# A change to a kernel

A Trainium2 kernel in raw Bass. Each change is traced through the code before it is run; then its result is given, and at the end why.

## The inputs

From the reference program:

~~~python
D_MODEL = 1024
BATCH = 1
SEQ = 1024
DEPTH = 2
DEC_BATCH = 8
DEC_SEQ = 8
PAST_LEN = 2048
PAGE_SIZE = 128
N_EVEN = (DEPTH + 1) // 2
N_ODD = DEPTH // 2
HEAD_DIM = 64
NSA_HEADS = 8
NSA_KV_HEADS = 2
NSA_GROUP = NSA_HEADS // NSA_KV_HEADS
CMP_BLOCK = 64
SEL_BLOCK = CMP_BLOCK
CMP_HIDDEN = 64
SEL_TOPK = 16
NSA_WINDOW = 512
SEL_FORCE = 1.0e4
SSM_HEADS = 8
SSM_HEAD_DIM = 64
SSM_D_INNER = SSM_HEADS * SSM_HEAD_DIM
SSM_GROUPS = 2
SSM_STATE = 128
SSM_CONV = 4
SSM_CHUNK = 128
SSM_CONV_DIM = SSM_D_INNER + 2 * SSM_GROUPS * SSM_STATE
SWA_HEADS = 16
SWA_KV_HEADS = 2
SWA_GROUP = SWA_HEADS // SWA_KV_HEADS
SWA_WINDOW = 128
FFN_HIDDEN = -(-8 * D_MODEL // (3 * 256)) * 256
Q_BLK = 128
RMS_EPS = 1e-6
NSA_WIDTH = NSA_HEADS * HEAD_DIM
NSA_KV_WIDTH = 2 * NSA_KV_HEADS * HEAD_DIM
EVEN_SPLITS = (NSA_WIDTH, NSA_KV_WIDTH, NSA_KV_WIDTH, NSA_KV_WIDTH, 3 * NSA_HEADS, SSM_D_INNER, SSM_CONV_DIM, SSM_HEADS)
EVEN_PROJ = sum(EVEN_SPLITS)
F32 = jnp.float32
~~~

The reference program's inputs, by name, type and shape:

~~~text
x_prompt: float32 [1, 1024, 1024]
x_sample: float32 [8, 8, 1024]
cache_nsa_cmp_kv: float32 [1, 160, 128, 2, 2, 64]
cache_nsa_slc_kv: float32 [1, 160, 128, 2, 2, 64]
state_nsa_win_kv: float32 [1, 8, 512, 2, 2, 64]
state_ssm: float32 [1, 8, 8, 64, 128]
state_ssm_conv: float32 [1, 8, 3, 1024]
state_swa_kv: float32 [1, 8, 128, 2, 2, 64]
page_table: int32 [8, 16]
norm_mix: float32 [2, 1024]
norm_ffn: float32 [2, 1024]
norm_final: float32 [1024]
w_in_even: float32 [1, 1024, 2848]
w_out_even: float32 [1, 1024, 1024]
cmp_pe_k: float32 [1, 64, 64]
cmp_w1_k: float32 [1, 64, 64, 64]
cmp_w2_k: float32 [1, 64, 64]
cmp_pe_v: float32 [1, 64, 64]
cmp_w1_v: float32 [1, 64, 64, 64]
cmp_w2_v: float32 [1, 64, 64]
ssm_conv_w: float32 [1, 4, 1024]
ssm_conv_b: float32 [1, 1024]
ssm_dt_bias: float32 [1, 8]
ssm_a_log: float32 [1, 8]
ssm_d: float32 [1, 8]
ssm_norm: float32 [1, 512]
w_in_odd: float32 [1, 1024, 1280]
w_out_odd: float32 [1, 1024, 1024]
swa_sinks: float32 [1, 16]
w_gate_up: float32 [2, 1024, 5632]
w_down: float32 [2, 2816, 1024]
~~~

## The kernel

This version passes the check below. Parts that the changes do not touch are left out, as marked.

~~~python
from contextlib import ExitStack
import numpy as np
import concourse.bass as bass
from concourse import mybir
F32 = mybir.dt.float32
F32R = mybir.dt.float32r
I32 = mybir.dt.int32
ALU = mybir.AluOpType
ACT = mybir.ActivationFunctionType
AX_X = mybir.AxisListType.X
P = 128
HALF = 64
D_MODEL = 1024
KC = D_MODEL // P
SEQ = 1024
# ... lines 16 to 19 left out
PT = SEQ // P
# ... lines 21 to 25 left out
HD = 64
G = 2
R0 = 4
R1 = 8
BLK = 64
NCB = PAST // BLK
PCB = SEQ // BLK
# ... lines 33 to 69 left out
END = {name: 4 * (n + 1) for n, name in enumerate(STAGES)}
def slopes(n):
    return 2.0 ** (-8.0 * np.arange(1, n + 1) / n)
def constants():
# ... lines 74 to 86 left out
    tc = np.arange(PT)[None, :, None] * P + p[:, None, None] - ((np.arange(PCB) + 1) * BLK - 1)[None, None]
    c["bias_cmp"] = np.stack([np.where(tc >= 0, -s0[g * R0 + r] * tc, NEG)
                              for r in range(R0) for g in range(G)], 2)
    hh = p // PCB
# ... lines 91 to 93 left out
    c["dec_off"] = sl[:, None] * np.arange(BLK)[None]
    c["dec_blk"] = -sl[:, None] * (PAST + t[:, None] - BLK * np.arange(NCB)[None])
    dw = WIN0 + t[:, None] - np.arange(WIN0)[None]
    c["dec_win"] = np.where(dw <= WIN0, -sl[:, None] * dw, NEG)
    c["dec_cmp"] = -sl[:, None] * (PAST + t[:, None] - ((np.arange(NCB) + 1) * BLK - 1)[None])
# ... lines 99 to 103 left out
    row = 32 * np.arange(NB // 2)[:, None] + 16 * b2[None] + 8 * g[None] + t[None]
# ... lines 105 to 127 left out
INPUTS = ["x_prompt", "x_sample", "cache_nsa_cmp_kv", "cache_nsa_slc_kv", "state_nsa_win_kv", "state_ssm",
          "state_ssm_conv", "state_swa_kv", "page_table", "norm_mix", "norm_ffn", "norm_final", "w_in_even",
          "w_out_even", "cmp_pe_k", "cmp_w1_k", "cmp_w2_k", "cmp_pe_v", "cmp_w1_v", "cmp_w2_v", "ssm_conv_w",
# ... lines 131 to 142 left out
        self.engine, self.sem, self.n = engine, sem, 0
# ... lines 144 to 147 left out
def build(nc, d, const):
    ctx = ExitStack()
    with ctx:
# ... lines 151 to 153 left out
        def sem(name):
            if name not in sems:
                sems[name] = ctx.enter_context(nc.semaphore(name))
            return sems[name]
# ... lines 158 to 174 left out
        def at(start, *shape, parts=P):
            size = int(np.prod(shape))
            v = arena[0:parts, start:start + size]
            if len(shape) == 2:
                v = v.rearrange("p (a b) -> p a b", a=shape[0])
            if len(shape) == 3:
                v = v.rearrange("p (a b c) -> p a b c", a=shape[0], b=shape[1])
            if len(shape) == 4:
                v = v.rearrange("p (a b c e) -> p a b c e", a=shape[0], b=shape[1], c=shape[2])
            return v
# ... lines 185 to 213 left out
        w2 = sb("w2", [P, 2, HD])
# ... lines 215 to 225 left out
        ps = ctx.enter_context(nc.psum_tensor("ps", [P, 8, 512], F32))
# ... lines 227 to 265 left out
        def out_panel0(m):
            src = d["w_out_even"][0]
            def pieces(w):
                n = slice(m * WCOL, (m + 1) * WCOL)
# ... lines 270 to 273 left out
        def out_panel1(m):
            src = d["w_out_odd"][0]
            def pieces(w):
                n = slice(m * WCOL, (m + 1) * WCOL)
# ... lines 278 to 304 left out
        def totals(pieces, slots):
            total, out = [0] * slots, []
            for n, p in enumerate(pieces):
# ... lines 308 to 330 left out
                self.panel += 1
                self.e.wait_ge(w_ready[n % SLOTS], w_count[n])
                return wp[n % SLOTS] if n else w_kv0
            def free_panel(self, semaphore, value):
                panel_done.append((semaphore, value))
            def unit_start(self, s):
                if self.seen[s]:
                    self.e.wait_ge(unit_free[s], self.seen[s])
                self.seen[s] += 1
            def pass_unit(self, s, n=1):
                self.seen[s] += n
            def unit_wait(self, s):
                self.seen[s] += 1
                self.e.wait_ge(unit_ready[s], self.seen[s])
        def gain(kind, l=0):
            return {"mix": KC * l, "ffn": 2 * KC + KC * l, "final": 4 * KC, "ssm": 5 * KC}[kind]
# ... lines 347 to 353 stand in the diff
        ROWS = (1 + PT + 80, 48)
        xg = [at(o, m + SHIFT, 256) for o, m in zip((kv0, kv0 + 2176), ROWS)]
        cmp_raw = at(0, PT, 256)
        xraw = at(31488, KC, T)
# ... lines 358 to 364 stand in the diff
        sinkx = at(40320, 1, P, parts=1)[:, 0]
        cmp_new = at(41600, 1, 256, parts=TS)[:, 0]
        spare = rstd[:].rearrange("p a b -> p (a b)")[:, 4 * NT * SH:]
        hid = [spare[:, 0:4 * ROWS[0]].rearrange("p (k n) -> p k n", k=2), at(0, 2, 2 * ROWS[1])]
        vcT = [spare[:, 4 * ROWS[0]:4 * ROWS[0] + 2 * BATCH[0][1]], at(256, 1, 2 * (BATCH[1][1] - BATCH[1][0]))[:, 0]]
        pe_hid = cst[:, 712:714]
        acc = [at(kv0 + k * T, T, 1)[:, :, 0] for k in range(2)]
        causal, causal8 = cst[:, 0:128], cst[0:TS, 128:192]
        own_seq, last_tok = cst[0:TS, 192:200], cst[0:TS, 200:264]
        conv_pack = cst[:, 264:264 + XC * 27].rearrange("p (c k) -> p c k", c=XC)
        kcp, vcp = cst[:, 480:480 + PCB], cst[:, 496:624]
        adt = cst[:, 624:624 + NT * SH].rearrange("p (i h) -> p i h", h=SH)
        dt_bias, a_exp = cst[:, 696:704], cst[:, 704:712]
        soft = [rstd[:].rearrange("p a b -> p (a b)")[:, k * NT * SH:(k + 1) * NT * SH].rearrange("p (i h) -> p i h", h=SH)
                for k in range(4)]
        tail = xbc[:, :, XS0:].rearrange("p c (b t) -> p c b t", b=NB)
# ... lines 381 to 390 left out
        loads = {
# ... lines 392 to 401 left out
            "w2_in": [(w2[0:HD, 0], d["cmp_w2_k"][0]), (w2[HD:, 0], d["cmp_w2_k"][0]),
                      (w2[0:HD, 1], d["cmp_w2_v"][0]), (w2[HD:, 1], d["cmp_w2_v"][0])],
            "pe_in": [(xg[0][b * BLK:(b + 1) * BLK, 1 + PT, kv * P + g * HD:kv * P + (g + 1) * HD], d[n][0])
                      for kv, n in enumerate(("cmp_pe_k", "cmp_pe_v")) for b in range(2) for g in range(G)],
# ... lines 406 to 413 left out
        def load(e, name, after=None):
# ... lines 415 to 428 left out
        def toks(i):
            return slice(i * P, i * P + tile_n(i))
        rs_flat = rstd[:].rearrange("p a b -> p (a b)")[:, 0:T]
        PIECES = [("kv", m, i) for m in range(3) for i in range(NT)]
        for kind, units in (("x", XC), ("q", R0), ("z", R0)):
            PIECES += [(kind, u, j) for u in range(units) for j in range(len(SPLIT))]
        FIRST = {kind: [p[0] for p in PIECES].index(kind) for kind in ("kv", "x", "q", "z")}
        def piece_bank(p):
            return 4 + p % 4 if p < FIRST["q"] else 6 + p % 2
        def by_act(p):
            kind, _, i = PIECES[p]
            return kind in "xqz" or kind == "kv" and i % 2 == 0
# ... lines 441 to 454 left out
        class Pieces:
# ... lines 456 to 460 left out
            def one(self):
# ... lines 462 to 465 left out
                if kind in "xqz" and u % 2 == 0 and i == 0 or kind == "kv" and i == 0:
# ... lines 467 to 470 left out
                for k in range(KC):
                    if kind == "kv":
# ... lines 473 to 480 left out
                if kind in "xqz" and u % 2 == 1 and i == len(SPLIT) - 1 or kind == "kv" and i == NT - 1:
                    self.E.free_panel(sem("piece"), p + 1)
        class Evict:
            def __init__(self, e, act):
                self.e, self.act, self.n = e, act, 0
            def __call__(self, count=1):
                for _ in range(count):
# ... lines 488 to 498 left out
                    if kind == "kv":
# ... lines 500 to 513 left out
        def front_pe(pe, E):
# ... lines 515 to 556 left out
            for q in range(W1_CHUNKS):
# ... lines 558 to 569 left out
            piece(4)
            values_pe(pe, 0)
            piece(5)
            step_wait(pe, "dve", "blocks0")
            pe.wait_ge(sem("rows_laid"), 2)
            for q in range(W1_CHUNKS, 2 * W1_CHUNKS):
                hidden_pe(pe, q)
                piece(HIDDEN_PIECES[q - W1_CHUNKS])
            piece(1)
            keys_pe(pe, 1)
            piece(1)
            values_pe(pe, 1)
            step_wait(pe, "dve", "packed")
            for c in range(XC):
                mm = nc.tensor.transpose(ps[0:27, 4 + c // 4, (c % 4) * P:(c % 4 + 1) * P], conv_pack[:, c], ident[:])
            mm.then_inc(sem("front_pe"), 1)
# ... lines 586 to 613 stand in the diff
        def values_pe(pe, batch):
            first, last = BATCH[batch]
            step_wait(pe, "dve", f"keys{batch}")
            for s in range((last - first) // NPAGE):
                mm = nc.tensor.transpose(ps[0:NCB, 2 + s // 4, (s % 4) * P:(s % 4 + 1) * P],
                                         vcT[batch][:, s * NCB:(s + 1) * NCB], ident[:])
            mm.then_inc(sem("front_pe"), 1)
        def front_dve(dve, E):
            v, ch = nc.vector, E.chain
            v.memset(eps_c[:], EPS)
            v.memset(ones[:], 1.0).then_inc(sem("front_dve"), 1)
            v.memset(gd[:, PT], 0.0)
            def setup():
                loaded(dve, "setup_in")
                v.tensor_copy(sinkx.rearrange("p (h t) -> p h t", t=DL),
                              row40[0:1, 0:16].unsqueeze(2).to_broadcast([1, 16, DL])).then_inc(sem("front_dve"), 1)
                step_wait(dve, "pe", "sink_row")
                v.tensor_copy(cols[:], ps[:, 6, 0:84])
                v.tensor_scalar(sinks[:], ps[:, 6, 128:144].rearrange("p (g r) -> p r g", g=G), -1.0, None, ALU.mult)
                for h2 in range(2):
                    half = slice(h2 * HD, (h2 + 1) * HD)
                    v.tensor_copy(d_col[half, :], ps[half, 6, 144 + h2:152:2])
# ... lines 636 to 638 left out
                dve.sem_inc(sem("front_dve"), 1)
            evict = Evict(dve, False)
            for step in range(NT + 2):
# ... lines 642 to 651 left out
                if 1 <= step <= NT:
                    i, n = step - 1, tile_n(step - 1)
                    dve.wait_ge(sem("normed_tr"), i + 1)
                    for h in range(2):
                        g = cols[:, gain("mix") + 4 * h:gain("mix") + 4 * h + 4]
                        mm = v.tensor_tensor(hT[:, 4 * h:4 * h + 4, toks(i)],
                                             ps[:, h, 0:4 * n].rearrange("p (c t) -> p c t", c=4),
                                             g.unsqueeze(2).to_broadcast([P, 4, n]), ALU.mult)
# ... lines 660 to 666 left out
            dve.wait_ge(sem("w1_used"), W1_CHUNKS)
            v.tensor_copy(pe_hid, ps[:, 0:2, 0]).then_inc(sem("front_dve"), 1)
# ... lines 669 to 672 left out
            v.tensor_copy(tail[:, :, :, 0:XPAD], ps[:, 2, 0:192].rearrange("p (c b k) -> p c b k", c=XC, b=NB))\
                .then_inc(sem("front_dve"), 1)
# ... lines 675 to 685 left out
            i.then_inc(sem("front_dve"), 1)
            ssm_dve(dve, E)
        def softplus_dve(dve, E):
# ... lines 689 to 691 left out
            ch(v.tensor_tensor(x, gd[:, :, 24:32], dt_bias.unsqueeze(1).to_broadcast([P, NT, SH]), ALU.add))
            ch(v.tensor_scalar(e, x, -1.0, None, ALU.mult))
            v.tensor_tensor(e, e, x, ALU.max).then_inc(sem("front_dve"), 1)
# ... lines 695 to 705 left out
            v.scalar_tensor_tensor(out=adt, in0=dt, scalar=-1.0, in1=a_exp.unsqueeze(1).to_broadcast([P, NT, SH]),
                                   op0=ALU.mult, op1=ALU.mult).then_inc(sem("front_dve"), 1)
# ... lines 708 to 712 left out
        def taps_dve(dve, E, c):
# ... lines 714 to 716 left out
            i = v.tensor_copy(conv_pack[:, c, XPAD:27].rearrange("p (b k) -> p b k", b=NB), tail[:, c, :, DL:DL + XPAD])
            if c == XC - 1:
                i.then_inc(sem("front_dve"), 1)
            for k in range(1, CONV):
                w = cols[:, CONV_W + k * XC + c:CONV_W + k * XC + c + 1]
                for out, taps in conv_parts(c):
                    i = v.scalar_tensor_tensor(out=out, in0=taps[k], scalar=w, in1=out, op0=ALU.mult, op1=ALU.add)
                if k < CONV - 1:
                    E.chain(i)
            i.then_inc(sem("conv_sum"), 1)
        def keys_dve(dve, E, batch):
            v = nc.vector
            m, (first, last) = ROWS[batch], BATCH[batch]
            step_wait(dve, "pe", f"w2{batch}")
            got = ps[:, 2:4, 0:2 * m].rearrange("p b (k n) -> p k n b", k=2)
            r, n = ROW0[batch], last - first
            v.tensor_copy(kcT.rearrange("p (n b) -> p n b", b=2)[:, first:last], got[:, 0, r:r + n])
            if batch == 0:
                v.tensor_copy(kcp.rearrange("p (n b) -> p n b", b=2), got[:, 0, 1:1 + PT])
                for h in range(8):
                    v.tensor_copy(vcp[:, h * PCB:(h + 1) * PCB].rearrange("p (n b) -> p n b", b=2), got[:, 1, 1:1 + PT])
            v.tensor_copy(vcT[batch].rearrange("p (n b) -> p n b", b=2), got[:, 1, r:r + n]).then_inc(sem("front_dve"), 1)
        def values_dve(dve, E, batch):
            s0, s1 = BATCH[batch][0] // NPAGE, BATCH[batch][1] // NPAGE
            step_wait(dve, "pe", f"values{batch}")
            for k, s in enumerate(range(s0, s1, 4)):
                e = min(s + 4, s1)
                i = nc.vector.tensor_copy(vc[:, s:e, :], ps[0:NCB, 2 + k, 0:(e - s) * P].rearrange("p (b c) -> p b c", b=e - s))
            i.then_inc(sem("front_dve"), 1)
        def front_act(act, E):
            load(act, "table_in")
            load(act, "setup_in")
            step_wait(act, "dve", "ones")
            nc.scalar.activation(small[:, 63:64], eps_c[:], ACT.Sqrt)
            evict = Evict(act, True)
            def root(i):
                n = tile_n(i)
                x_loaded(act, i)
                E.chain(nc.scalar.activation(sq_junk[0:n], xin[i][0:n], ACT.Square, accum_out=rtok[0:n, i:i + 1]))
                nc.scalar.activation(rtok[0:n, i:i + 1], rtok[0:n, i:i + 1], ACT.Sqrt, scale=1.0 / D_MODEL, bias=eps_c[0:n])\
# ... lines 757 to 773 left out
            nc.scalar.activation(soft[1], soft[1], ACT.Exp, scale=-1.0).then_inc(sem("front_act"), 1)
# ... lines 775 to 806 left out
        def hidden_act(act, batch):
            act.wait_ge(sem("w1_used"), (batch + 1) * W1_CHUNKS)
            step_wait(act, "dve", "pe_hid")
            for kv in range(2):
                i = nc.scalar.activation(hid[batch][:, kv], ps[:, kv, 0:2 * ROWS[batch]], ACT.Gelu_apprx_tanh,
                                         bias=pe_hid[:, kv:kv + 1])
            i.then_inc(sem("front_act"), 1)
# ... lines 814 to 817 left out
        def page_rows(batch, p, n):
            r = ROW0[batch] + p - BATCH[batch][0]
            return xg[batch][:, r:r + n]
        def lay_pages(pool, E, batch, p):
            k = p - BATCH[batch][0]
            n = min(LANDED, BATCH[batch][1] - p)
            pool.wait_ge(sem(f"pages_in{k // LANDED}"), 16 * (n + batch * LANDED))
            for i in range(p, p + n, SHIFT):
                lay_rows(E, page_rows(batch, i, SHIFT), page_rows(batch, i + SHIFT, SHIFT))
        def front_pool(pool, E):
# ... lines 828 to 838 left out
            lay_rows(E, xg[0][:, 0:1], xg[0][:, 1 + PT:2 + PT])
            for i in range(0, PT, SHIFT):
                lay_rows(E, xg[0][:, 1 + i:1 + i + SHIFT], cmp_raw[:, i:i + SHIFT])
            lay_pages(pool, E, 0, 0)
            pool.wait_ge(sem("conv_stored"), 32)
            for q in range(W1SLOTS):
# ... lines 845 to 848 left out
            for q in range(W1SLOTS, W1_CHUNKS + W1SLOTS):
                pool.wait_ge(sem("w1_used"), q - W1SLOTS + 1)
# ... lines 851 to 855 left out
            store(pool, rows(d["win_prompt"][0, 0]).rearrange("(i p) n -> p i n", p=P), kvt[:, 4:PT, 256:512])
            for b in range(NB):
                store(pool, rows(d["win_sample"][0, b])[WIN0 - DL:], kvt[b * DL:(b + 1) * DL, PT, 256:512])
            for p in range(BATCH[1][0], BATCH[1][1], LANDED):
                lay_pages(pool, E, 1, p)
            pool.sem_inc(sem("rows_laid"), 1)
            for q in range(W1_CHUNKS + W1SLOTS, 2 * W1_CHUNKS):
                pool.wait_ge(sem("w1_used"), q - W1SLOTS + 1)
                w1_load(pool, q)
            store(pool, d["win_sample"][0, :, 0:WIN0 - DL].rearrange("b t a g e -> b (t a g e)"),
                  d["state_nsa_win_kv"][0, :, DL:].rearrange("b t a g e -> b (t a g e)"))
            store(pool, d["swa_sample"][0, :, 0:WIN1 - DL].rearrange("b t a g e -> b (t a g e)"),
                  d["state_swa_kv"][0, :, DL:].rearrange("b t a g e -> b (t a g e)"))
            step_wait(pool, "dve", "conv_out")
            pool.dma_start(d["conv_prompt"][0, 0], conv_out[0:XPAD]).then_inc(sem("conv_stored"), 16)
            pool.dma_start(d["conv_sample"][0].rearrange("b k n -> (b k) n"), conv_out[XPAD:27])\
# ... lines 872 to 881 stand in the diff
            return pool_view[bass.ds(page, 1)].rearrange("a p n -> p (a n)")
        def page_loads(e, pool_view, slot, first, count, semaphore):
            pages = [e.value_load(table[0:1, first + i:first + i + 1], min_val=0, max_val=159) for i in range(count)]
            for i, page in enumerate(pages):
                e.dma_start(slot(i), page_of(pool_view, page)).then_inc(semaphore, 16)
        def page_values(e, first, last):
            return [e.value_load(table[0:1, p:p + 1], min_val=0, max_val=159) for p in range(first, last)]
        def numbered_pages(e, batch, first, numbers):
            for p, page in enumerate(numbers, first):
                e.dma_start(page_rows(batch, p + SHIFT, 1)[:, 0], page_of(cmp_pages, page))\
                    .then_inc(sem(f"pages_in{(p - BATCH[batch][0]) // LANDED}"), 16)
        def cache_pages(sp, batch, first, last):
            p = first
            while p < last:
                k = p - BATCH[batch][0]
                n = min(LD, LANDED - k % LANDED, last - p)
                page_loads(sp, cmp_pages, lambda i: page_rows(batch, p + SHIFT + i, 1)[:, 0], p, n, sem(f"pages_in{k // LANDED}"))
                p += n
        def front_sp(sp, weights):
# ... lines 901 to 917 left out
            sp.wait_ge(sem("w1_used"), W1_CHUNKS)
# ... lines 919 to 922 left out
            sp.wait_ge(sem("w1_used"), 2 * W1_CHUNKS)
# ... lines 924 to 930 left out
        def ssm_pe(pe, E, piece):
            def before(c):
# ... lines 933 to 942 left out
                if c == PT:
                    nc.tensor.matmul(ps[0:TS, 1, 320:328], last_tok, dtok[0:TS, PT, 8:16], start=True, stop=True)
                    for h in range(SH):
                        j = h // 2
                        nc.tensor.matmul(ps[h % 2 * HD:(h % 2 + 1) * HD, 1, 448 + 8 * j:456 + 8 * j],
                                         adt[0:TS, PT, h:h + 1].to_broadcast([TS, HD]), own_seq, start=True, stop=True)
                for h in range(SH):
                    mm = nc.tensor.matmul(ps[:, 2 + h // 4, (h % 4) * n:(h % 4 + 1) * n],
                                          adt[0:n, c, h:h + 1].to_broadcast([n, P]), causal if c < PT else causal8,
# ... lines 952 to 1014 left out
        def scores_pe(pe):
            for p in range(FIRST["z"] - 2, FIRST["z"]):
                piece_evicted(pe, p)
            for i in range(PT):
                for r in range(R0):
                    for g in range(G):
                        o = (i * R0 + r) * PCB
                        half = slice(g * HD, (g + 1) * HD)
                        mm = nc.tensor.matmul(ps[:, 6 + g, o:o + PCB], qT[half, r, toks(i)], kcp[half], start=True, stop=True)
            mm.then_inc(sem("front_pe"), 1)
            step_wait(pe, "dve", "kc_added")
        def ssm_dve(dve, E):
            v, ch = nc.vector, E.chain
            def operands(c):
# ... lines 1029 to 1033 left out
                v.tensor_tensor(m_xdt[s][0:n], ps[0:n, 0].rearrange("p (h e) -> p h e", h=SH),
                                dtok[0:n, c, 0:8].unsqueeze(2).to_broadcast([n, SH, HD]), ALU.mult)
                if c == PT:
                    v.tensor_tensor(m_de[s][0:n], ps[0:n, 1, 320:328], dtok[0:n, c, 8:16], ALU.subtract)
                v.tensor_tensor(m_cb[s][0:n, :, 0:n], ps[0:n, 1, 256:512].rearrange("p (g t) -> p g t", g=G)[:, :, 0:n],
                                (causal if c < PT else causal8).unsqueeze(1).to_broadcast([n, G, n]), ALU.mult)
                for g in range(G):
# ... lines 1041 to 1044 left out
                    i = v.tensor_tensor(m_seg[s][0:n, 4 * g:4 * g + 4, 0:n], ac, dt.unsqueeze(2).to_broadcast([n, 4, n]),
# ... lines 1046 to 1050 left out
                v.tensor_tensor(m_xw[s][0:n], m_xdt[s][0:n], m_de[s][0:n].unsqueeze(2).to_broadcast([n, SH, HD]), ALU.mult)
                if c < PT:
                    ch(v.tensor_copy(m_all[s], m_eac[s][:, :, n - 1]))
                for g in range(G):
                    e = m_eac[s][:, 4 * g:4 * g + 4, 0:n]
                    v.tensor_tensor(e, e, xc[:, 6 + g, t].unsqueeze(1).to_broadcast([P, 4, n]), ALU.mult)
                dve.wait_ge(sem("ssm_l"), k + 1)
                for g in range(G):
                    e = m_seg[s][0:n, 4 * g:4 * g + 4, 0:n]
                    i = v.tensor_tensor(e, e, m_cb[s][0:n, g, 0:n].unsqueeze(1).to_broadcast([n, 4, n]), ALU.mult)
# ... lines 1061 to 1067 left out
            def state_and_output(c):
# ... lines 1069 to 1071 left out
                else:
                    ch(v.tensor_tensor(m_st[:], m_st[:], m_all[(c + 1) % 2].unsqueeze(2).to_broadcast([P, SH, HD]), ALU.mult))
# ... lines 1074 to 1078 left out
            for g in range(G):
                i = v.tensor_tensor(m_bd[g], m_bt[0][0:TS, g].unsqueeze(1).to_broadcast([TS, NB, SN]),
                                    own_seq.unsqueeze(2).to_broadcast([TS, NB, SN]), ALU.mult)
            i.then_inc(sem("front_dve"), 1)
# ... lines 1083 to 1102 left out
            v.tensor_copy(s0t, ps[:, 4]).then_inc(sem("front_dve"), 1)
        def scores_dve(dve):
# ... lines 1105 to 1110 left out
            i.then_inc(sem("front_dve"), 1)
        def scores_max_dve(dve, E):
            v, ch = nc.vector, E.chain
            step_wait(dve, "dve", "kc_added")
            s3 = sc.rearrange("p i (h n) -> p (i h) n", n=PCB)
            ch(v.tensor_reduce(cm, s3, AX_X, ALU.max))
            ch(v.tensor_scalar(cm, cm, FLOOR, None, ALU.max))
            v.tensor_tensor(s3, s3, cm.unsqueeze(2).to_broadcast([P, 64, PCB]), ALU.subtract).then_inc(sem("front_dve"), 1)
        def scores_p_dve(dve, E):
            v, ch = nc.vector, E.chain
            s3 = sc.rearrange("p i (h n) -> p (i h) n", n=PCB)
# ... lines 1122 to 1129 left out
            v.tensor_tensor(s3, s3, cden.unsqueeze(2).to_broadcast([P, 64, PCB]), ALU.mult).then_inc(sem("front_dve"), 1)
# ... lines 1131 to 1161 left out
                    nc.scalar.activation(sc, sc, ACT.Exp).then_inc(sem("front_act"), 1)
# ... lines 1163 to 1177 left out
        sc = at(2816, PT, 8 * PCB)
        bias_cmp = at(kv0 + 5376, PT, 8 * PCB)
# ... lines 1180 to 1226 left out
        def window_load(e, b):
            src = d["state_nsa_win_kv"][0, b].rearrange("(j p) a g e -> p j a (g e)", p=P)
            for h, dst in enumerate((win_k[b], win_v[b])):
                e.dma_start(dst, src[:, :, h]).then_inc(sem(f"win_in{SEQ_SLOT[b]}"), 16)
        def attn_pe(pe, E):
# ... lines 1232 to 1234 left out
            for k, (dst0, col) in enumerate(((0, 0), (3, 256))):
                for i in range(NT):
# ... lines 1237 to 1239 left out
                    if k == 0 and i == NT - 1:
                        mm = nc.tensor.transpose(ps[:, 2, 256:384], vcp, ident[:])
# ... lines 1242 to 1249 left out
            def score(u):
# ... lines 1251 to 1255 left out
                for a in range(0, n * P, 512):
                    b = min(a + 512, n * P)
                    for g in range(G):
                        half = slice(g * HD, (g + 1) * HD)
                        mm = nc.tensor.matmul(scores(u, g)[:, a:b], qT[half, r, toks(i)],
                                              (kS, kW)[br][half, j0 * P + a:j0 * P + b], start=True, stop=True)
# ... lines 1262 to 1295 left out
            def factors(ri):
                pe.wait_ge(sem("at_s"), ri + 1)
                for br in range(2):
                    for g in range(G):
                        k = 4 * (ri % 2) + 2 * br + g
                        mm = nc.tensor.matmul(ps[g * HD:(g + 1) * HD, 6 + ri % 2, (2 + br) * P:(3 + br) * P],
                                              scal[:, k:k + 1].to_broadcast([P, HD]), ident[:], start=True, stop=True)
# ... lines 1303 to 1321 left out
            for k, (a, b) in enumerate(SPLIT):
# ... lines 1323 to 1332 left out
        def attn_dve(dve, E):
# ... lines 1334 to 1336 left out
            v.tensor_tensor(vbd, ps[:, 2, 256:384].unsqueeze(1).to_broadcast([P, R0, P]), cmp_diag, ALU.mult)\
# ... lines 1338 to 1341 left out
            i.then_inc(sem("front_dve"), 1)
# ... lines 1343 to 1372 left out
            def new_rows():
# ... lines 1374 to 1377 left out
                for g in range(G):
                    half = slice(g * HD, (g + 1) * HD)
                    i = v.tensor_copy(qbd[half, :, g * 32:(g + 1) * 32].rearrange("p b (r t) -> p b r t", r=R0),
                                  qT[half, :, SEQ:].rearrange("p r (b t) -> p b r t", b=NB))
# ... lines 1382 to 1451 left out
        def halves(places, keys, vals, pages):
            at_k, at_v = ([places[slot] + half * P for slot, half in which] for which in (keys, vals))
# ... lines 1454 to 1467 left out
        dec_off, pick = at(24128, 1, BLK)[:, 0], at(24192, 1, 24)[:, 0]
# ... lines 1469 to 1475 left out
        ds, dw = at(46192, NCB + 1, BLK), at(b0, 1, WIN0 + TS)[:, 0]
# ... lines 1477 to 1538 left out
        def dec_pages(e, b, pages):
            for j, page in enumerate(pages):
# ... lines 1541 to 1554 left out
        def dec_pe(pe, E):
            loaded(pe, "dec_in")
            pe.wait_ge(sem("q_rows"), 1)
            for b in range(NB):
                part = slice(b % 2 * HD, (b % 2 + 1) * HD)
# ... lines 1560 to 1587 left out
            def score_pair(p, j):
                pair = [(b, slice(b % 2 * HD, (b % 2 + 1) * HD)) for b in (2 * p, 2 * p + 1)]
# ... lines 1590 to 1600 left out
            def values(bp):
# ... lines 1602 to 1620 left out
                pair = [(b, slice(b % 2 * HD, (b % 2 + 1) * HD)) for b in (2 * bp, 2 * bp + 1)]
                selected, window, compressed = (slice(k * P, (k + 1) * P) for k in (1, 2, 3))
# ... lines 1623 to 1747 left out
        def copy_out(act, bp):
            k = dgroups.index(("o", bp, 0))
            act.wait_ge(sem("dt_tr"), k + 1)
            for b in (2 * bp, 2 * bp + 1):
                for g in range(G):
                    half = slice(g * HD, (g + 1) * HD)
                    c = b % 2 * HD + g * 32
                    t0 = SEQ + b * DL
                    i = nc.scalar.copy(oN[half, :, t0:t0 + DL],
                                       ps[half, 6 + k % 2, c:c + 32].rearrange("p (r t) -> p r t", r=R0))
            i.then_inc(sem("dt_cp_act"), 1)
        def dec_dve(dve, E):
# ... lines 1760 to 1762 left out
            for k, (a, b) in enumerate(SPLIT):
# ... lines 1764 to 1769 left out
            ch(v.tensor_tensor(pc, ps[:, 0, 0:P].rearrange("p (b n) -> p b n", b=4),
                               dec_cmp.unsqueeze(1).to_broadcast([P, 4, NCB]), ALU.add))
            ch(v.tensor_reduce(m4, pc, AX_X, ALU.max))
            v.tensor_tensor(gp, ps[:, 1, 0:96].rearrange("p (b n) -> p b n", b=4),
                            pick.unsqueeze(1).to_broadcast([P, 4, 24]), ALU.mult)
            v.tensor_tensor(pc, pc, m4.unsqueeze(2).to_broadcast([P, 4, NCB]), ALU.subtract).then_inc(sem("dt_dve"), 1)
# ... lines 1776 to 1780 left out
            v.tensor_tensor(pc, pc, d4.unsqueeze(2).to_broadcast([P, 4, NCB]), ALU.mult).then_inc(sem("dt_dve"), 1)
# ... lines 1782 to 1784 left out
            v.tensor_tensor(pc, pc, grow[:, :, 0:1].to_broadcast([P, 4, NCB]), ALU.mult)
            dve.wait_ge(sem("dt_dve"), 4)
            def read_chunk(j):
                dve.wait_ge(sem("dt_qk"), j + 1)
                return v.tensor_tensor(ds[:, 8 * j:8 * j + 8], ps[:, j].rearrange("p (a c) -> p a c", c=BLK),
                                       dec_off.unsqueeze(1).to_broadcast([P, 8, BLK]), ALU.add)
# ... lines 1791 to 1798 left out
            v.tensor_tensor(sel_bd, imp.unsqueeze(1).to_broadcast([P, 4, NCB]),
                            pair_own.unsqueeze(2).to_broadcast([P, 4, NCB]), ALU.mult).then_inc(sem("dt_dve"), 1)
# ... lines 1801 to 1811 left out
            for bp in range(NB // 2):
# ... lines 1813 to 1815 left out
                if bp == NPAIR - 1:
                    dve.wait_ge(sem("dt_pv"), 2)
                    v.tensor_tensor(last_bias.rearrange("p a (b c) -> p a b c", c=BLK),
                                    dec_off.unsqueeze(1).unsqueeze(1).to_broadcast([P, NCB // 2, 2, BLK]),
                                    selb[:, bp, 0:NCB].rearrange("p (a b) -> p a b", b=2).unsqueeze(3)
                                    .to_broadcast([P, NCB // 2, 2, BLK]), ALU.add).then_inc(sem("dt_bias"), 1)
# ... lines 1822 to 1830 left out
                if bp == NPAIR - 1:
                    dve.wait_ge(sem("dt_read"), 2 * bp + 1)
                    v.tensor_tensor_reduce(ds[:, NCB], ds[:, NCB], selb[:, bp, NCB:].to_broadcast([P, BLK]), -1.0, -NEG,
                                           ALU.add, ALU.min, small[:, 7:8]).then_inc(sem("dt_bias"), 1)
                    dve.wait_ge(sem("dt_bias"), 2)
                    v.tensor_tensor_reduce(ds[:, 0:NCB].rearrange("p (a b) c -> p a (b c)", b=2),
                                           ps[:, 0:4].rearrange("p a (b c) -> p (a b) c", c=2 * BLK), last_bias, -1.0,
                                           small[:, 7:8], ALU.add, ALU.min, small[:, 0:1]).then_inc(sem("dt_m"), 1)
                    v.tensor_tensor(dw[:, 0:WIN0], ps[:, 4], dec_win, ALU.add).then_inc(sem("dt_read"), 1)
                elif bp:
                    v.tensor_tensor(ds[:, 0:NCB], ps[:, 0:4].rearrange("p a (b c) -> p (a b) c", c=BLK),
                                    dec_off.unsqueeze(1).to_broadcast([P, NCB, BLK]), ALU.add)
                    v.tensor_tensor(dw[:, 0:WIN0], ps[:, 4], dec_win, ALU.add).then_inc(sem("dt_read"), 1)
                dve.wait_ge(sem("dt_read"), 2 * bp + 2)
                if bp == 0:
                    ch(v.tensor_tensor(selb[:, :, 0:NCB], selb[:, :, 0:NCB], dec_blk.unsqueeze(1).to_broadcast([P, 4, NCB]),
                                       ALU.add))
                if bp < NPAIR - 1:
                    v.tensor_tensor_reduce(ds, ds, selb[:, bp].unsqueeze(2).to_broadcast([P, NCB + 1, BLK]), -1.0, -NEG,
# ... lines 1850 to 1891 left out
        def split_unit(pe, E, s, n, w_of, x_of, before=None):
            E.unit_start(s)
            order = [(kind, k) for k in range(n) for kind in ("hh", "hl", "lh")]
            for m, (kind, k) in enumerate(order):
# ... lines 1896 to 1899 left out
                for j, (a, b) in enumerate(SPLIT):
                    mm = nc.tensor.matmul(ps[:, 3 * s + j, 0:b - a], w, x[:, a:b], start=m == 0, stop=m == len(order) - 1)
            mm.then_inc(unit_ready[s], 1)
        def lead_pair(pe, E, w_of, x_of, before, between=None):
            parts = [[(kind, k) for k in range(KC) for kind in ("hh", "lh")], [("hl", k) for k in range(KC)]]
            for part, order in enumerate(parts):
                for s in range(2):
                    if part == 0:
                        E.unit_start(s)
                    for m, (kind, k) in enumerate(order):
# ... lines 1910 to 1913 left out
                        for j, (a, b) in enumerate(SPLIT):
# ... lines 1915 to 1920 left out
        def lead_down(pe, E, n, w_of, x_of, made):
            early = max(n - 2, 1)
            for s, chunks in ((0, range(n - 1)), (1, range(early)), (0, (n - 1,)), (1, range(early, n))):
                if 0 in chunks:
                    E.unit_start(s)
                for k in chunks:
                    made(k)
                    (wh, wl), (xh, xl) = w_of(s, k), x_of(k)
                    for m, (w, x) in enumerate(((wh, xh), (wh, xl), (wl, xh))):
                        for j, (a, b) in enumerate(SPLIT):
# ... lines 1931 to 1948 left out
            mm.then_inc(sem("sums"), 1)
# ... lines 1950 to 1952 left out
            mm.then_inc(sem("sums"), 1)
# ... lines 1954 to 1960 left out
            act.wait_ge(sem("sums"), E.after("sums", 2) + 1)
# ... lines 1962 to 1964 left out
            act.wait_ge(sem("sums"), E.count["sums"])
# ... lines 1966 to 1982 left out
        def residual_dve(dve, E, g0=None, split=True, at_once=False, back=False):
# ... lines 1984 to 1996 left out
            for u in range(KC):
# ... lines 1998 to 2000 left out
                for j, (a, b) in enumerate(SPLIT):
# ... lines 2002 to 2020 left out
        def out_pe(pe, E, l):
            before = parts_ready(pe, E, "o_hi", "o_lo")
            for m in range(4):
# ... lines 2024 to 2027 left out
                for s in range(2 if m else 0):
                    c = slice(s * P, (s + 1) * P)
# ... lines 2030 to 2041 left out
        def ffn_pe(pe, E, final=False):
            first = parts_ready(pe, E, "h_hi", "h_lo")
            for kind, f, e in FSTEPS:
                if kind == "up":
# ... lines 2046 to 2049 left out
                    for s in range(2 if f else 0):
                        c = slice(s * P, (s + 1) * P)
# ... lines 2052 to 2068 left out
                for c in range(0, D_MODEL, n):
                    hi, lo = split_panel(pe, E, n)
                    cols_of = [slice(u * P, (u + 1) * P) for u in range(n // P)]
# ... lines 2072 to 2084 left out
        def ffn_dve(dve, E, g0, split):
            v = nc.vector
            for kind, k, e in FSTEPS:
                if kind == "up":
# ... lines 2089 to 2092 left out
                    for j, (p, q) in enumerate(SPLIT):
# ... lines 2094 to 2099 left out
                    for j, (p, q) in enumerate(SPLIT):
# ... lines 2101 to 2112 left out
        Q_UNITS = [("q", 0), ("kv", None), ("q", 2), ("q", 4), ("q", 6)]
        def proj1_pe(pe, E):
            first = parts_ready(pe, E, "h_hi", "h_lo")
            for kind, r in Q_UNITS:
                hi, lo = split_panel(pe, E, WCOL)
                if kind == "q":
# ... lines 2119 to 2121 left out
                    for s in range(2 if r else 0):
                        c = slice(s * P, (s + 1) * P)
# ... lines 2124 to 2132 left out
                for i in range(NT):
                    s, t, n = i % 2, toks(i), tile_n(i)
                    E.unit_start(s)
                    for k in range(KC):
                        for m, (x, w) in enumerate(((h_hi, hi), (h_lo, hi), (h_hi, lo))):
# ... lines 2138 to 2159 left out
        def proj1_dve(dve, E):
# ... lines 2161 to 2163 left out
            for kind, r in Q_UNITS:
                if kind == "q":
                    for s in range(2):
                        E.unit_wait(s)
                        for j, (a, b) in enumerate(SPLIT):
# ... lines 2169 to 2198 left out
        POS = {kind: n for n, (kind, _) in enumerate(items) if kind != "unit"}
# ... lines 2200 to 2210 left out
        def swa_pe(pe, E):
# ... lines 2212 to 2214 left out
            for n in range(N1 + 4):
                if n < N1:
# ... lines 2217 to 2219 left out
                    if kind == "unit":
                        r, i2 = U1[u]
                        for k in range(4):
                            i, g = 2 * i2 + k // 2, k % 2
                            half = slice(g * HD, (g + 1) * HD)
                            o = P if i == 0 else 0
                            c = (k // 2) * 2 * P
                            mm = nc.tensor.matmul(slot(n)[:, g, c + o:c + 2 * P],
                                                  qT1[half, r, toks(i)], kT1[half, (i - 1) * P + o:(i + 1) * P],
# ... lines 2229 to 2247 left out
                if u is not None:
# ... lines 2249 to 2263 left out
                    for ii in range(2):
                        for g in range(G):
                            k = 2 * ii + g
                            mm = nc.tensor.matmul(ps[g * HD:(g + 1) * HD, 6 + u % 2, (2 + ii) * P:(3 + ii) * P],
                                                  den6[u % 6][:, k:k + 1].to_broadcast([P, HD]), ident[:], start=True, stop=True)
# ... lines 2269 to 2352 left out
        def sample_dve(dve, E, kind, from8, bank):
# ... lines 2354 to 2356 left out
            elif kind == "old":
                loaded(dve, "raw1_in")
                i = v.tensor_tensor(sd1[:, :, 0:P], from8, buf1.unsqueeze(1).to_broadcast([P, NB, P]), ALU.add)
# ... lines 2360 to 2365 left out
            else:
                for g in range(G):
                    half = slice(g * HD, (g + 1) * HD)
                    src = from8[half].rearrange("p b (g r t) -> p b g r t", g=G, r=R1)
                    for b4 in range(2):
                        dst = oT1[half, :, SEQ + 32 * b4:SEQ + 32 * (b4 + 1)].rearrange("p r (b t) -> p b r t", b=4)
# ... lines 2372 to 2379 left out
        def swa_act(act, E):
            for n in range(N1 + 4):
# ... lines 2382 to 2395 left out
                if u is not None:
# ... lines 2397 to 2399 left out
                    E.chain(nc.scalar.copy(s1[u % 3][:, :, 2 * P].rearrange("p (i g) -> p i g", i=2),
                                           sinks[:, r].unsqueeze(1).to_broadcast([P, 2, 2])))
# ... lines 2402 to 2411 left out
        def swa_pool(pool, E):
# ... lines 2413 to 2418 left out
            for g in range(G):
                half = slice(g * HD, (g + 1) * HD)
                i = nc.gpsimd.tensor_copy(qbd1[half, :, g * HD:(g + 1) * HD].rearrange("p b (r t) -> p b r t", r=R1),
                                          qT1[half, :, SEQ:].rearrange("p r (b t) -> p b r t", b=NB))
            i.then_inc(sem("sd_pool"), 1)
            pool.wait_ge(sem("sd_dve"), 1)
            for b in range(0, NB, 2):
                i = nc.gpsimd.tensor_tensor(sd1[:, b:b + 2], sd1[:, b:b + 2],
                                            small[:, 48 + b:50 + b].unsqueeze(2).to_broadcast([P, 2, WIN1 + TS]), ALU.subtract)
            i.then_inc(sem("sd_pool"), 1)
            pool.wait_ge(sem("sd_dve"), 2)
            for b in range(0, NB, 2):
                i = nc.gpsimd.tensor_tensor(sd1[:, b:b + 2], sd1[:, b:b + 2],
                                            small[:, 8 + b:10 + b].unsqueeze(2).to_broadcast([P, 2, WIN1 + TS]), ALU.mult)
# ... lines 2433 to 2450 left out
        def fin_roots(j):
            return [(P, slice(3 * j, min(3 * j + 3, PT)))] + ([(TS, slice(PT, NT))] if j == 2 else [])
        def final_pe(pe, E, n, w_of, x_of, made):
# ... lines 2454 to 2471 left out
            def final_chunk(j, u, k):
                a, b = FIN[j]
                (wh, wl), (xh, xl) = w_of(u, k), x_of(k)
                for m, (w, x) in enumerate(((wh, xh), (wh, xl), (wl, xh))):
# ... lines 2476 to 2507 left out
        def final_dve(dve, E):
# ... lines 2509 to 2525 left out
            for j, (a, b) in enumerate(FIN):
# ... lines 2527 to 2540 left out
        def final_act(act, E):
# ... lines 2542 to 2551 left out
            for j, (a, b) in enumerate(FIN):
# ... lines 2553 to 2612 left out
        def _(dve):
            E = Engine(dve, nc.vector, "dve")
            front_dve(dve, E)
# ... lines 2616 to 2641 left out
        def _(sp):
# ... lines 2643 to 2667 left out
            for k, (a, b) in enumerate(X_BACK):
# ... lines 2669 to 2685 left out
def kernel(**inputs):
# ... lines 2687 to 2701 left out
    got = run(nc, [arrays], core_ids=[0]).results[0]
    return tuple(got[f"out_{name}"] for name, _ in OUTPUTS)
~~~

## The check

Each version is built for the chip and then run in the instruction-level simulator with its race detector on. The run must end, and the outputs must be finite and agree with the reference within bounds. A version can fail by a data race, a semaphore race, a deadlock, NaN or inf, wrong values, a read of memory that it has not written, or a refusal by the build. The simulator fills memory that was never written with NaN and refuses most reads of bytes that still belong to an earlier tile.

## Change 1, to the kernel above

~~~diff
--- before.py
+++ after.py
@@ -347,7 +347,7 @@
         CONV_W, CONV_B = 44, 76
         ROW0 = (1 + PT, 0)
         BATCH = ((0, 80), (80, ALLPAGES))
-        EQ = 32
+        EQ = 16
         W1SLOTS = 2
         SHIFT = 4
         LANDED = 32
@@ -358,7 +358,7 @@
         xin = [at(i * D_MODEL if i < 4 else 26368 + (i - 4) * D_MODEL, D_MODEL, 1)[:, :, 0] for i in range(NT)]
         xn = [at(kv2 + k * D_MODEL, D_MODEL, 1)[:, :, 0] for k in range(2)]
         sq_junk = at(kv2 + 2 * D_MODEL, D_MODEL, 1)[:, :, 0]
-        w1c = [at(s * EQ * HD, EQ, HD) for s in range(W1SLOTS)]
+        w1c = [at(s * 2 * EQ * HD, 2, EQ, HD) for s in range(W1SLOTS)]
         conv_in = blocks[0:NB * XPAD, NB * NCB:]
         conv_out = at(3072, 1, 1024, parts=(NB + 1) * XPAD)[:, 0]
         rows84 = at(40192, 1, P, parts=84)[:, 0]
@@ -586,28 +586,32 @@
             step_wait(pe, "dve", "blocks1")
             pe.wait_ge(sem("xc"), XC)
             ssm_pe(pe, E, piece)
-        W1_CHUNKS = 2 * BLK // EQ
+        W1_CHUNKS = BLK // EQ
         HIDDEN_PIECES = (3, 3, 3, 2)
         SSM_PIECES = (2, 2, 2, 2, 2, 2, 1, 1)
         def hidden_pe(pe, q):
-            batch, kv, n0 = q // W1_CHUNKS, q % W1_CHUNKS * EQ // BLK, q * EQ % BLK
+            batch, n0 = q // W1_CHUNKS, q % W1_CHUNKS * EQ
             m = ROWS[batch]
-            pe.wait_ge(sem(f"w1_in{q % W1SLOTS}"), 32 * (q // W1SLOTS + 1))
+            pe.wait_ge(sem(f"w1_in{q % W1SLOTS}"), 64 * (q // W1SLOTS + 1))
             for n in range(EQ):
                 e = n0 + n
-                c = kv * P + G * e
-                for b in range(2):
-                    half = slice(b * BLK, (b + 1) * BLK)
-                    mm = nc.tensor.matmul(ps[half, kv, 0:2 * m], w1c[q % W1SLOTS][half, n], xg[batch][half, 0:m, c:c + G],
-                                          start=e == 0, stop=e == BLK - 1)
+                for kv in range(2):
+                    c = kv * P + G * e
+                    for b in range(2):
+                        half = slice(b * BLK, (b + 1) * BLK)
+                        mm = nc.tensor.matmul(ps[hid_half(kv, b), kv, 0:2 * m], w1c[q % W1SLOTS][half, kv, n],
+                                              xg[batch][half, 0:m, c:c + G], start=e == 0, stop=e == BLK - 1)
             mm.then_inc(sem("w1_used"), 1)
+        def hid_half(kv, b):
+            h = b if kv == 0 else 1 - b
+            return slice(h * HD, (h + 1) * HD)
         def keys_pe(pe, batch):
             m = ROWS[batch]
             step_wait(pe, "act", f"hidden{batch}")
             for kv in range(2):
                 for b in range(2):
                     for g in range(G):
-                        half, o = slice(b * HD, (b + 1) * HD), (2 * kv + b) * m
+                        half = hid_half(kv, b)
                         mm = nc.tensor.matmul(ps[g * HD:(g + 1) * HD, 2 + b, kv * m:(kv + 1) * m], w2[half, kv],
                                               hid[batch][half, kv, g:2 * m:G], start=True, stop=True)
             mm.then_inc(sem("front_pe"), 1)
@@ -872,10 +876,11 @@
                 .then_inc(sem("conv_stored"), 16)
             ssm_pool(pool, E)
         def w1_load(e, q):
-            kv, n = q % W1_CHUNKS * EQ // BLK, q * EQ % BLK
-            for b in range(2):
-                e.dma_start(w1c[q % W1SLOTS][b * BLK:(b + 1) * BLK], d[("cmp_w1_k", "cmp_w1_v")[kv]][0][:, n:n + EQ])\
-                    .then_inc(sem(f"w1_in{q % W1SLOTS}"), 16)
+            n = q % W1_CHUNKS * EQ
+            for kv, w in enumerate(("cmp_w1_k", "cmp_w1_v")):
+                for b in range(2):
+                    e.dma_start(w1c[q % W1SLOTS][b * BLK:(b + 1) * BLK, kv], d[w][0][:, n:n + EQ])\
+                        .then_inc(sem(f"w1_in{q % W1SLOTS}"), 16)
         def page_of(pool_view, page):
             if len(pool_view.shape) == 4:
                 return pool_view[bass.ds(page, 1)].rearrange("a p h n -> p (a h) n")
~~~

### Trace

1. The diff, hunk by hunk.
- Hunk 1: `EQ` goes from 32 to 16.
- Hunk 2: `w1c[s]` becomes [128, 2, 16, 64] at `s * 2 * EQ * HD`.
- Hunk 3a: `W1_CHUNKS = BLK // EQ`; `hidden_pe` now issues both kv per chunk, waits for 64 per trip on `w1_in{slot}`, and writes `ps[hid_half(kv, b), kv, ...]` in banks 0 and 1.
- Hunk 3b: the new `hid_half` swaps the halves for kv = 1; `keys_pe` uses it for `w2` and `hid`, and `o` is dropped.
- Hunk 4: `w1_load` issues four DMAs per chunk into `w1c[slot][half, kv]`.

2. Space and counts. Before, a slot was 32·64 = 2048 floats at 0 and 2048. After, it is 2·16·64 = 2048 floats at the same offsets, ending at 4096, so the footprint is identical. `W1_CHUNKS` was 128/32 = 4 and is 64/16 = 4. `HIDDEN_PIECES` keeps four entries, and the waits on `w1_used` at 4 and 8 still mean the end of batch 0 and of batch 1, with one increment per chunk.

3. Load semaphores. Each `w1_load` adds 4·16 = 64 to `w1_in{q % 2}`. PE waits for 64 at q = 0 and 1, 128 at q = 2 and 3, 192 at q = 4 and 5, 256 at q = 6 and 7. Can a wait be filled by a later load? Load q ≥ 2 follows `pool.wait_ge(sem("w1_used"), q - W1SLOTS + 1)`, which chunk q−2 increments after its wait on the same semaphore. Each wait is therefore the full total issued so far. The load calls in the first two loops are left out. The increment sits on the last matmul, and the Trainium skill, "TensorE: Matmul & The Clock Gate", states that matmuls start and end in program order, so the slot has been read before it is refilled.

4. Indices. For q = 0, n0 = 0 and e runs 0..15; q = 3 gives e = 48..63; q = 4 is batch 1 with n0 = 0; q = 7 gives 48..63. The source slice `[:, n:n + EQ]` uses the same n0, so `w1c[..][half, kv, n]` holds row e of the weight for kv. Column c = kv·128 + 2e is at most 128 + 126 = 254, and `c:c + 2` ends at 256, inside `xg`. All four blocks (kv, b) of a slot are written by the four DMAs before the wait passes. Output width is 2·89 = 178 or 96 floats, inside one bank. Each DMA lands 16·64 contiguous floats per partition.

5. Accumulation bits. Four groups are now open at once: (kv0, b0) in bank 0 partitions 0–63, (kv0, b1) in bank 0 partitions 64–127, (kv1, b0) in bank 1 partitions 64–127, (kv1, b1) in bank 1 partitions 0–63. Does one `start` clear another group's bits? The Trainium skill, "PSUM — Partial Sum Buffer", gives the cleared region as one bank times the quadrants written. The four groups own four disjoint bank-by-half regions, each started at e = 0 and stopped at e = 63, so none clears another.

6. Row tiles writing one bank and quadrant. The same page warns that two TensorE writes from different row tiles of one tiling mode into one bank × quadrant collide. Row tile b = 0 (SBUF partitions 0–63) writes bank 0 lower and bank 1 upper; row tile b = 1 writes bank 0 upper and bank 1 lower. No bank-by-half region receives both row tiles within `hidden_pe`. New is the tile position with row 0 and column 64, and row 64 with column 0: the operands `w1c[..][half]` and `xg[..][half]` start on the same partition, and the output starts at 0 or 64, which are allowed positions. `scores_pe` already pairs a row start of 64 with an output at partition 0, and `factors` a row start of 0 with an output at 64, but the closing fact is the rule that row follows the SBUF start and column the PSUM start independently.

7. Timing of bank 1. Previously bank 1 was first written at q = 2 and q = 6; now at q = 0 and q = 4. Could a reader of bank 1 still be active? For batch 1, the readers are the `pe_hid` copy and `hidden_act(0)`, which waits on "pe_hid" and then reads banks 0 and 1, incrementing on its last activation (kv = 1). `keys_pe(pe, 0)` waits on "hidden0"; its call is in left-out lines, but `values_pe(pe, 0)` waits on "keys0", whose DVE step waits on "w20", so that wait precedes q = 4. For batch 0, the earlier reader is the loop `ps[:, h, 0:4 * n]` with h = 0, 1 on DVE; `mm` ends as the bank 1 read. The wait that guards bank 0 before q = 0 is in left-out lines 558–569 and 660–666. The interleaved pieces use banks 4–7, by `piece_bank`.

8. The bias. `pe_hid` is copied from `ps[:, 0:2, 0]`, column 0 being row 0, g = 0 of `xg[0]`, which is laid from row 1 + PT. For kv = 1 partitions 0–63 now hold the b = 1 result and 64–127 the b = 0 result. The bias is applied per partition to `ps[:, kv]` of the same bank, so it is swapped in the same way as the data for both batches. Also "pe_in" loads the same `d[n][0]` for both b, so both halves carry equal values.

9. `hid` and `keys_pe`. `hid[batch][:, kv]` copies the PSUM partition layout: `hid[.][0:64, 1]` is block b = 1. `keys_pe` reads `hid_half(1, 1)` = 0:64 for b = 1 and 64:128 for b = 0, matching step 5. "w2_in" loads the same weight into `w2[0:HD, kv]` and `w2[HD:, kv]`, so `w2[half, kv]` is right in either half. Outputs stay at `ps[g half, 2 + b, kv * m:(kv + 1) * m]`, so `keys_dve` reads unchanged positions. The removed `o` appears nowhere in the matmul.

10. Row tiles in `keys_pe`. Before, bank 2 received only row tile 0–63 and bank 3 only row tile 64–127. The order now runs:
- kv0 b0: rows 0–63, bank 2, g = 0 then g = 1 (partitions 0–63, 64–127).
- kv0 b1: rows 64–127, bank 3, both halves.
- kv1 b0: rows 64–127, bank 2, both halves.
- kv1 b1: rows 0–63, bank 3, both halves.
Bank 2 partitions 0–63 is written by matmul 1 from row tile 0 and by matmul 5 from row tile 64; bank 3 by matmul 3 from row tile 64 and matmul 7 from row tile 0. Is there a wait between them? The loop has none; the only semaphore is `mm.then_inc(sem("front_pe"), 1)` after all eight. Disjoint columns (kv·m) do not separate them, since the warning in step 6 is by bank and quadrant, and software must synchronise different row tiles. Program order of start and end does not prevent overlap, as matmuls on different row groups run concurrently. This is an unordered same-bank, same-quadrant pair of TensorE writes from different row tiles.

11. Weighing. Counts, indices, accumulation groups, bias and values close. The bank 1 guard of step 7 rests partly on left-out lines and is only a possible fault. The finding of step 10 stands in printed lines on every run, first at `keys_pe(pe, 0)`: matmul 5 writes bank 2 from another row tile than matmuls 1 and 2 with no semaphore between. The forecast is a PSUM bank conflict reported as a data race.

Verdict before the run: it fails with a data race (chance of passing: 30 in 100).

### Result

The version failed with a data race.

~~~text
PsumBankConflict: PSUM bank conflict (core 0): PE WRITE(ps) and the earlier PE WRITE(ps) both use PSUM bank 2, partitions 0-31, and nothing orders them: the earlier instruction is PE instruction #662 and engine PE is only synchronized with PE instructions through #629. PSUM collision: two Tensor Engine matmuls from different row tiles (stationary operands at SBUF partitions 0 and 64, tiling mode 64x64) write the same PSUM bank quadrant (partitions 0-63 and 0-63) without ordering. The PE array runs different row tiles of one tiling mode concurrently; on trn2 this is NRT error 1004 (PSUM_COLLISION) at 4 or more fp32 columns per matmul and silently wrong sums at 1-2 columns.
Prior Instruction I-801 :  PE Matmult wait:S[front_act]>=2 out=[dt.float32@ps_set+1024:[[4096, 64], [1, 89]]] in=[dt.float32@rstd_set+288:[[1104, 64], [2, 89]], dt.float32@w2_set:[[128, 64], [1, 64]]] start_tensor_calc=True stop_tensor_calc=True tile_size=(64, 64) tile_position=(0, 0) 
Current Instruction I-805 :  PE Matmult out=[dt.float32@ps_set+1113:[[4096, 64], [1, 89]]] in=[dt.float32@rstd_set+71122:[[1104, 64], [2, 89]], dt.float32@w2_set+8256:[[128, 64], [1, 64]]] start_tensor_calc=True stop_tensor_calc=True tile_size=(64, 64) tile_position=(64, 0) 
  Fi
~~~

## Trying a fix

Step 10 of the trace found this fault. I-801 is its matmul 1, from row tile 0 at `ps_set+1024`; I-805 is matmul 5, from row tile 64 at `ps_set+1113`, that is 1024 + 89. Choosing the bank by row tile cures it without a semaphore, if `keys_dve` reads kv = 1 from the exchanged banks.

~~~diff
--- before.py
+++ after.py
@@ -613,5 +613,5 @@
                     for g in range(G):
                         half = hid_half(kv, b)
-                        mm = nc.tensor.matmul(ps[g * HD:(g + 1) * HD, 2 + b, kv * m:(kv + 1) * m], w2[half, kv],
+                        mm = nc.tensor.matmul(ps[g * HD:(g + 1) * HD, 2 + (b ^ kv), kv * m:(kv + 1) * m], w2[half, kv],
                                               hid[batch][half, kv, g:2 * m:G], start=True, stop=True)
             mm.then_inc(sem("front_pe"), 1)
@@ -739,6 +739,9 @@
                 v.tensor_copy(kcp.rearrange("p (n b) -> p n b", b=2), got[:, 0, 1:1 + PT])
                 for h in range(8):
-                    v.tensor_copy(vcp[:, h * PCB:(h + 1) * PCB].rearrange("p (n b) -> p n b", b=2), got[:, 1, 1:1 + PT])
-            v.tensor_copy(vcT[batch].rearrange("p (n b) -> p n b", b=2), got[:, 1, r:r + n]).then_inc(sem("front_dve"), 1)
+                    for b in range(2):
+                        v.tensor_copy(vcp[:, h * PCB + b:(h + 1) * PCB:2], ps[:, 3 - b, m + 1:m + 1 + PT])
+            for b in range(2):
+                i = v.tensor_copy(vcT[batch][:, b:2 * n:2], ps[:, 3 - b, m + r:m + r + n])
+            i.then_inc(sem("front_dve"), 1)
         def values_dve(dve, E, batch):
             s0, s1 = BATCH[batch][0] // NPAGE, BATCH[batch][1] // NPAGE
~~~

Bank 2 then receives only row tile 0 and bank 3 only row tile 64, for both kv and both batches. The reads follow: block b of kv = 1 comes from bank 3 − b and goes to every second column from b, 80 or 48 per block for `vcT` and 8 for `vcp`. No semaphore or step count is added. What remains is a wrong stride, another reader in left-out lines, and the guard of bank 1 at q = 0. Chance of passing: 86 in 100.

The patched version passed the check.

The run confirms the bank exchange together with the `keys_dve` reads; neither was tested alone, and the patched version was not run on a chip. The patch cures the fault and adds no wait. It costs nine more copies in batch 0 and one in batch 1. "Bank 2 then receives only row tile 0" holds within `keys_pe`: `values_pe` also writes `2 + s // 4`, after its wait on "keys".

## Why change 1 failed

The rule that decides the case is in the Trainium skill, "PSUM — Partial Sum Buffer": TensorE writes from different row tiles of one tiling mode into one bank and quadrant must be synchronised by software. Before the change `half` followed b, as the output bank did, so within `keys_pe` each bank had one row tile.

A chip is exposed too: the page reports error 1004 at four or more columns, and these matmuls write 89; this kernel on a chip is not run.

The trace in hindsight. Step 10 decided it and holds. Step 3 rested on left-out `w1_load` calls, and step 7 on left-out lines for the guard of banks 0 and 1 before q = 0 and for the call of `keys_pe(pe, 0)`. Step 7 places that guard in lines 558–569 and 660–666, which the printed code does not show: lines 515 to 556, before the loop over q, are left out too and may hold it. The patched version leaves `hidden_pe` and `w1_load` as changed, so the possible bank 1 fault of step 7 does not appear in the simulator. It also removes the second pair of step 10, matmuls 3 and 7 on bank 3, through the same bank index.

To carry over. When a change moves the start partition of a matmul's operands, or the bank or partitions of its output, or drops a wait between matmuls, list for every matmul of the unsynchronised run its row tile, tiling mode, bank and quadrants, and check that no bank and quadrant receives two row tiles of one tiling mode; disjoint columns do not separate them.
